# A change to a kernel

A Trainium2 kernel in raw Bass for eight cores. Each change is traced through the code before it is run; then its result is given, and at the end why.

## The inputs

From the reference program:

~~~python
D_MODEL = 2048
BATCH = 1
SEQ = 256
DEPTH = 1
GRID_W = 64
NA_HEADS = 16
NA_HEAD_DIM = 64
NA_WIDTH = NA_HEADS * NA_HEAD_DIM
NA_WIN_R = 8
NA_WIN_C = 16
GLA_HEADS = 4
GLA_DK = D_MODEL // (2 * GLA_HEADS)
GLA_DV = D_MODEL // GLA_HEADS
GLA_K = GLA_HEADS * GLA_DK
GLA_V = GLA_HEADS * GLA_DV
GLA_GATE_RANK = 16
GLA_TAU = 16.0
GLA_CHUNK = 64
PEER_HEADS = 8
PEER_NKEYS = 128
PEER_N = PEER_NKEYS * PEER_NKEYS
PEER_DKEY = 256
PEER_TOPK = 16
PEER_BLOCK = 128
PLE_DIM = 256
LN_EPS = 1e-5
DEEPNORM_ALPHA = (2.0 * DEPTH) ** 0.25
DEEPNORM_BETA = (8.0 * DEPTH) ** -0.25
IN_SPLITS = (NA_WIDTH, NA_WIDTH, NA_WIDTH, GLA_K, GLA_K, GLA_V, GLA_V, GLA_GATE_RANK, GLA_GATE_RANK, D_MODEL, D_MODEL)
IN_WIDTH = sum(IN_SPLITS)
IN_SPLIT_POINTS = tuple(int(c) for c in np.cumsum(IN_SPLITS)[:-1])
kernel_name = 'hybrid_natten_gla_peer_encoder'
_drawn_inputs = setup_inputs
def setup_inputs(seed: int = 0) -> dict:
    key = jax.random.key(seed)
    ks = jax.random.split(key, 25)
    def nrm(k, shape, scale):
        return jax.random.normal(k, shape, jnp.float32) * scale
    L, D = DEPTH, D_MODEL
    return {
        'x': nrm(ks[0], (BATCH, SEQ, D), 1.0),
        'p': nrm(ks[1], (L, BATCH, SEQ, PLE_DIM), 1.0),
        'ln_emb_g': 1.0 + nrm(ks[2], (D,), 0.02),
        'ln_emb_b': nrm(ks[3], (D,), 0.02),
        'w_in': nrm(ks[4], (L, D, IN_WIDTH), D ** -0.5),
        'b_in': nrm(ks[5], (L, IN_WIDTH), 0.01),
        'na_rpb': nrm(ks[6], (L, NA_HEADS, 2 * NA_WIN_R - 1, 2 * NA_WIN_C - 1), 0.1),
        'gla_gk_up_f': nrm(ks[7], (L, GLA_GATE_RANK, GLA_K), GLA_GATE_RANK ** -0.5),
        'gla_gk_bias_f': nrm(ks[8], (L, GLA_K), 0.01),
        'gla_gk_up_b': nrm(ks[9], (L, GLA_GATE_RANK, GLA_K), GLA_GATE_RANK ** -0.5),
        'gla_gk_bias_b': nrm(ks[10], (L, GLA_K), 0.01),
        'gla_norm_g': 1.0 + nrm(ks[11], (L, GLA_DV), 0.02),
        'w_proj_a': nrm(ks[12], (L, NA_WIDTH, D), NA_WIDTH ** -0.5),
        'w_proj_b': nrm(ks[13], (L, GLA_V, D), GLA_V ** -0.5),
        'w_out': nrm(ks[14], (L, D, D), DEEPNORM_BETA * D ** -0.5),
        'ln_a_g': 1.0 + nrm(ks[15], (L, D), 0.02),
        'ln_a_b': nrm(ks[16], (L, D), 0.02),
        'peer_wq': nrm(ks[17], (L, D, PEER_HEADS * PEER_DKEY), D ** -0.5),
        'peer_sub_keys': nrm(ks[18], (L, PEER_HEADS, 2, PEER_NKEYS, PEER_DKEY // 2), (PEER_DKEY // 2) ** -0.5),
        'peer_u': nrm(ks[19], (L, PEER_N, D), D ** -0.5),
        'peer_v': nrm(ks[20], (L, PEER_N, D), DEEPNORM_BETA),
        'w_ple': nrm(ks[21], (L, PLE_DIM, D), DEEPNORM_BETA * PLE_DIM ** -0.5),
        'w_ple_gate': nrm(ks[22], (L, D, D), D ** -0.5),
        'ln_b_g': 1.0 + nrm(ks[23], (L, D), 0.02),
        'ln_b_b': nrm(ks[24], (L, D), 0.02),
    }
def setup_inputs(seed=0):
    import zlib
    import numpy as np
    out = dict(_drawn_inputs(seed))
    spreads = {}
    factors = {'b_in': 2.969,
     'na_rpb': 2.956,
     'gla_gk_bias_f': 8.0,
     'gla_gk_bias_b': 8.0,
     'gla_norm_g': 3.68,
     'ln_b_g': 2.88,
     'ln_b_b': 2.837}
    for name, (base, spread) in spreads.items():
        noise = np.random.default_rng([zlib.crc32(name.encode()), seed]).standard_normal(out[name].shape)
        drawn = base * np.exp(spread * noise) if base else spread * noise
        out[name] = jnp.asarray(drawn.astype(out[name].dtype))
    for name, factor in factors.items():
        out[name] = (out[name] * factor).astype(out[name].dtype)
    return out
~~~

## The kernel

This version passes the check below. Parts that the changes do not touch are left out, as marked.

~~~python
from contextlib import ExitStack
import concourse.bass as bass
from concourse import mybir
CORES = 8
P = 128
D = 2048
T = 256
OWN = T // CORES
KC = D // P
FOLD = P // OWN
FW = D // FOLD
BLOCKS = T // P
NA_HEADS, NA_DIM, GRID_W, WIN_R, WIN_C = 16, 64, 64, 8, 16
NA_W = NA_HEADS * NA_DIM
GLA_HEADS, DK, DV, RANK, TAU = 4, 256, 512, 16, 16.0
GLA_K = GLA_HEADS * DK
KB = GLA_K // P
PEER_HEADS, NKEYS, TOPK = 8, 128, 16
HP = 2 * PEER_HEADS
SLOTS = PEER_HEADS * TOPK * OWN // P
PLE = 256
EPS = 1e-5
ALPHA = 2.0 ** 0.25
# ... lines 24 to 30 stand in the diff
C_GQ, C_GK = 3 * NA_W, 3 * NA_W + GLA_K
C_GV = C_GK + GLA_K
C_GG = C_GV + D
C_LR = C_GG + D
C_GA = C_LR + 2 * RANK
C_GB = C_GA + D
RING = 9
TILE = D
# ... lines 39 to 42 left out
TILES_OF = {"gq": 8, "nq": 8, "gk": 8, "nk": 8, "nv": 8, "gg": KC, "ga": KC, "gb": KC, "gv": KC, "pa": NA_W // P,
# ... lines 44 to 47 left out
def _stream():
    lights = [(m, k) for m in SPREAD for k in range(TILES_OF[m])]
    heavies = [(m, k) for m in HEAVY for k in range(TILES_OF[m])]
    order, done, share = [], 0, 0
# ... lines 52 to 56 left out
    for at, tile in ((2, ("rank", 0)), (4, ("up", 0)), (8, ("up", 1))):
        order.insert(at, tile)
    return order
STREAM = _stream()
AT = {tile: n for n, tile in enumerate(STREAM)}
DONE = {m: AT[m, n - 1] + 1 for m, n in TILES_OF.items()}
GATHERS = len(STREAM)
ROWS_RING = 6
# ... lines 65 to 72 stand in the diff
         ["pq_t", "key_scores", "b_sum", "b_var"])
SHORT_AT = {name: n for n, name in enumerate(SHORT)}
FOLDED = ["a_g", "a_b", "b_g", "b_b", "norm", "gg", "ga", "gb", "gv", "q"]
K_IDENT = 0
K_GROUP = K_IDENT + P
K_SAME = K_GROUP + P
K_TOKEN = K_SAME + P
K_MASK = K_TOKEN + OWN
# ... lines 81 to 88 stand in the diff
V_NV = V_NK + KB
V_RANK = V_NV + KB
V_COLS = V_RANK + 1
class Line:
    def __init__(self, eng, sem, nop=False):
        self.eng, self.sem, self.n, self.nop = eng, sem, 0, nop
    def step(self, ins):
        self.n += 1
        ins.then_inc(self.sem, 1)
        self.eng.wait_ge(self.sem, self.n)
        if self.nop:
            self.eng.nop(nofuse=True)
def encoder_layer(nc, x_in, consts, vectors, folded, na_bias, w_in, w_rank, decay_up,
# ... lines 102 to 104 left out
    with ExitStack() as ctx:
        def sb(name, cols, dt=F32):
            return ctx.enter_context(nc.sbuf_tensor(name, [P, cols], dt))
        def sem(name):
            return ctx.enter_context(nc.semaphore(name))
        ring = sb("weight_ring", RING * TILE)
        const = sb("constants", K_COLS)
        vec = sb("vector_table", V_COLS)
        fold = sb("folded_tables", 3 * FW)
        xn = sb("x_normed", BLOCKS * D)
        h_t = sb("h_features", KC * T)
        logs = sb("decay_logs", 2 * BLOCKS * GLA_K)
        decay = sb("decays", 2 * KB * DECAY_W)
        k_t = sb("keys_by_feature", KB * T)
        bias = sb("na_bias_table", 4 * NEAR)
        gq = sb("gla_q", DK)
        nq = sb("na_q", 256)
        gq_t = sb("gla_q_t", DK)
        nq_t = sb("na_q_t", 256)
        att = sb("gla_att", BLOCKS * P)
        att_b = sb("gla_att_back", BLOCKS * P)
        rank_t = sb("rank_t", T)
        y_t = sb("na_out_t", KB * OWN)
        row_sums = sb("att_row_sums", P)
        group_sums = sb("att_group_sums", P)
        h_own = sb("h_own", FW)
# ... lines 131 to 162 left out
        na_s = logs[:, 2 * NA_W:2 * NA_W + 4 * NEAR]
        na_pt = logs[:, 3 * NA_W:3 * NA_W + 5 * P]
        key_t = xn[:, 0:HP * NKEYS]
        rows = xn[:, D:2 * D]
# ... lines 167 to 187 left out
        def bank(n, a=0, b=FW, p0=0, p1=P):
            return ps[p0:p1, n * FW + a:n * FW + b]
# ... lines 190 to 193 left out
        iota = const[:, K_IOTA:K_IOTA + TOPK]
        iota_all = const[:, K_IOTA:K_IOTA + P]
        iota_tile = const[:, K_IOTA:K_IOTA + SLOTS]
        place = const[:, K_PLACE:K_PLACE + P]
        def mask(d):
# ... lines 199 to 207 stand in the diff
        def column(at):
            return vec[:, at:at + 1]
        def slot(pos, a=0, b=TILE, p0=0, p1=P):
            s = pos % RING * TILE
            return ring[p0:p1, s + a:s + b]
# ... lines 213 to 221 left out
        landed = [sem(f"tile_landed_{n}") for n in range(RING)]
        gathered = [sem(f"rows_gathered_{n}") for n in range(RING)]
        x_landed = [sem(f"x_landed_{n}") for n in range(2 * BLOCKS)]
        ident_landed, fold_landed, tables_landed, own_landed, keys_landed = (sem(n) for n in (
            "ident_landed", "folded_landed", "tables_landed", "own_landed", "keys_landed"))
        tile_used, hidden_done, rows_used = sem("tile_used"), sem("hidden_done"), sem("rows_used")
        consts_set = sem("consts_set")
        dve_line, act_line, top_line = sem("dve_line"), sem("act_line"), sem("top_line")
        emb_var, emb_std, emb_shift = sem("emb_var"), sem("emb_std"), sem("emb_shift")
        normed = [sem("normed_0"), sem("normed_1")]
# ... lines 232 to 237 stand in the diff
        heavy_act, heavy_dve = sem("all_tokens_taken_act"), sem("all_tokens_taken_dve")
        att_ready, sums_ready, shift_ready = sem("att_ready"), sem("row_sums_ready"), sem("att_shift_ready")
        gg_sig, a_sig, b_sig, rms_done = (sem(n) for n in ("gla_gate_sig", "sig_a_ready", "sig_b_ready", "rms_done"))
        na_max, na_exp, na_probs = sem("na_max"), sem("na_exp"), sem("na_probs")
        gains_done = sem("gains_done")
        merged, ln_square, h2_ready, out_ready = (sem(n) for n in (
            "merged", "ln_square", "h2_ready", "out_ready"))
        ple_sig, rest_ready, gates_shifted, gates_exp = (sem(n) for n in (
            "ple_sig", "residual2_ready", "gates_shifted", "gates_exp"))
        experts_ready, gelu_done, weights_ready = sem("experts_ready"), sem("gelu_done"), sem("expert_weights_ready")
        picks_coded, counted, held_ready, held_turned = (sem(n) for n in (
            "picks_coded", "experts_counted", "experts_held", "held_turned"))
        held_taken, picks_turned, picks_taken, ranked = (sem(n) for n in (
            "held_taken", "picks_turned", "picks_taken", "experts_ranked"))
        ranks_split, looked_up, lookup_taken, placed = (sem(n) for n in (
            "ranks_split", "ranks_looked_up", "lookup_taken", "picks_placed"))
        listed, once_ready, weights_placed, weights_moved = (sem(n) for n in (
            "experts_listed", "experts_once_ready", "weights_placed", "weights_moved"))
        out_stored = sem("out_stored")
        def short_bank(name):
            return 6 + SHORT_AT[name] % 2
        def wait_short(eng, name):
            eng.wait_ge(short_done, SHORT_AT[name] + 1)
        def wait_short_taken(eng, name):
            n = SHORT_AT[name]
            eng.wait_ge(short_taken[n % 2], n // 2 + 1)
# ... lines 264 to 267 left out
        def short_free(pe, name):
            n = SHORT_AT[name]
            emitted.append(name)
            assert len(emitted) == n + 1
            if n >= 2:
                pe.wait_ge(short_taken[n % 2], n // 2)
        block = ctx.enter_context(nc.Block())
        @block.sync
        def _(sp):
            def source(m, k):
                whole = {"pa": w_proj_a, "pb": w_proj_b, "wo": w_out, "wq": peer_wq, "pg": w_ple_gate, "ple": w_ple}
                if m in whole:
                    return slot(AT[m, k]), whole[m][k * P:(k + 1) * P, :]
# ... lines 281 to 288 stand in the diff
                for half in range(2):
                    a = tt * D + half * (D // 2)
                    sp.dma_start(xn[:, a:a + D // 2],
                                 x_in[2 * tt + half]).then_inc(x_landed[2 * tt + half], 16)
            for r in range(4):
                sp.dma_start(fold[32 * r:32 * r + FOLD, :], folded[r]).then_inc(fold_landed, 16)
            for pos, (m, k) in enumerate(STREAM):
                if (m, k) == ("up", 0):
                    sp.dma_start(const[:, K_SAME:K_COLS], consts[:, K_SAME:K_COLS]).then_inc(tables_landed, 16)
                if pos >= RING:
                    sp.wait_ge(tile_used, pos - RING + 1)
                dst, src = source(m, k)
                sp.dma_start(dst, src).then_inc(landed[pos % RING], 16)
            sp.wait_ge(out_ready, 1)
            sp.dma_start(out, tmp[:]).then_inc(out_stored, 16)
            sp.wait_ge(out_stored, 16)
        @block.gpsimd
        def _(pool):
# ... lines 307 to 312 stand in the diff
            for n in range(2 * SLOTS):
                g = n % SLOTS
                if n < SLOTS:
                    if n < ROWS_RING:
# ... lines 317 to 338 left out
        def _(pe):
            def mm(dst, lhs, rhs, start, stop):
                return pe.matmul(dst, lhs, rhs, start=start, stop=stop, skip_group_check=True)
# ... lines 342 to 344 left out
            def arrive(pos):
                pe.wait_ge(landed[pos % RING], 16 * (pos // RING + 1))
# ... lines 347 to 354 left out
            pe.wait_ge(feat_act, 4)
            pe.wait_ge(feat_dve, 4)
            pe.wait_ge(fold_landed, 16 * 4)
            pe.wait_ge(consts_set, 1)
# ... lines 359 to 366 stand in the diff
                    pe.wait_ge(rank_taken, 1)
                else:
# ... lines 369 to 378 stand in the diff
            def blocks_of(t):
                return lambda c: lambda k: t[:, k % 4 * P + k // 4 * OWN:k % 4 * P + (k // 4 + 1) * OWN]
            def light(m, k, lhs, table):
                pos, b = AT[m, k], LIGHT_BANK[m]
                wide = m not in ("gq", "nq")
                width = FW if wide else FW // 2
# ... lines 385 to 393 left out
                arrive(pos)
                last = k == TILES_OF[m] - 1
                for j in range(per):
                    for c in range(FOLD):
                        a = j * (D // 2) + c * width
# ... lines 399 to 404 stand in the diff
                    n = list(HEAVY).index(m)
                    if n > 0:
                        pe.wait_ge(heavy_act, n)
                        pe.wait_ge(heavy_dve, n)
                    else:
                        pe.wait_ge(z_abs, 2)
                arrive(pos)
                for j in range(2):
                    kk, last = 2 * k + j, k == 7 and j == 1
# ... lines 414 to 429 stand in the diff
                short_free(pe, name)
# ... lines 431 to 448 stand in the diff
                    for kb in range(2):
                        for h in range(GLA_HEADS):
                            a = (d * KB + 2 * h + kb) * DECAY_W
                            ins = mm(bank(b, d * T, (d + 1) * T, OWN * h, OWN * (h + 1)), decay[:, a + T:a + T + OWN],
                                     decay[:, a:a + T], kb == 0, kb == 1)
                ins.then_inc(short_done, 1)
            def att_turned():
                wait_short_taken(pe, "att")
# ... lines 457 to 462 left out
                ins.then_inc(short_done, 1)
            def att_row_sums():
# ... lines 465 to 468 left out
                ins.then_inc(short_done, 1)
            def att_of_h(n):
# ... lines 471 to 477 left out
                ins.then_inc(short_done, 1)
            def own_rows():
# ... lines 480 to 485 left out
                ins.then_inc(short_done, 1)
            def short_table(job, name):
                short_free(pe, job)
                spread(bank(short_bank(job)), name).then_inc(short_done, 1)
            def na_scores(e):
# ... lines 491 to 493 left out
                wait_short_taken(pe, "nq_t")
# ... lines 495 to 501 left out
                ins.then_inc(short_done, 1)
            def na_turn(jb):
# ... lines 504 to 516 left out
                ins.then_inc(short_done, 1)
            def na_values():
# ... lines 519 to 535 left out
                ins.then_inc(short_done, 1)
# ... lines 537 to 560 left out
            def rank_experts():
                pe.wait_ge(held_ready, 1)
                mm(bank(0, P, 2 * P), held, ident_b, True, True).then_inc(held_turned, 1)
                pe.wait_ge(held_taken, 1)
                mm(bank(0, 2 * P, 3 * P), held_t, above, True, False)
                mm(bank(0, 2 * P, 3 * P), above, total, False, True).then_inc(ranked, 1)
            def look_up():
                pe.wait_ge(ranks_split, 1)
                pe.wait_ge(picks_taken, OWN // 4)
                for n in range(OWN // 4):
                    if n >= 3:
                        pe.wait_ge(lookup_taken, n - 2)
                    for t in range(4):
                        dst = bank(1 + n % 3, t * P, (t + 1) * P)
# ... lines 575 to 590 left out
            def add_groups(name, col):
                short_free(pe, name)
                mm(bank(short_bank(name), 0, 1), same, small[:, col:col + 1], True, True).then_inc(short_done, 1)
# ... lines 594 to 598 left out
            def repeat_rows(c):
# ... lines 600 to 602 left out
                mm(bank(short_bank(name)), same[r, :], h2[r, :], True, True).then_inc(short_done, 1)
            def key_scores():
# ... lines 605 to 613 left out
                ins.then_inc(short_done, 1)
            def gq_turned():
                wait_light_taken(pe, "gq")
                turn("gq_t", gq, 2)
            def nq_turned():
                wait_light_taken(pe, "nq")
                turn("nq_t", nq, 2)
            def o_turned():
                wait_light_taken(pe, "gv")
                turn("o_t", tmp, 4)
            def pq_turned():
                wait_light_taken(pe, "wq")
# ... lines 626 to 633 stand in the diff
            after[first].append(gla_att)
            after[first + 1].append(att_turned)
            after[first + 2].append(own_rows)
            after[first + 5].append(att_row_sums)
            for n in range(KC // 4):
                after[first + 6 + n].append(lambda n=n: att_of_h(n))
            after[first + 10].append(lambda: short_table("norm", "norm"))
            first = AT["nk", 7] + 3
# ... lines 642 to 644 left out
            first = AT["nv", 7] + 2
# ... lines 646 to 708 left out
        def _(act):
            line = Line(act, act_line)
            def taken(name, ins):
                ins.then_inc(short_taken[SHORT_AT[name] % 2], 1)
# ... lines 713 to 716 left out
            for tt in range(BLOCKS):
                act.wait_ge(emb_var, tt + 1)
                act.activation(ln_sd[:, 2 * tt:2 * tt + 1], ln_mv[:, 2 * tt + 1:2 * tt + 2], ACT.Sqrt,
                               bias=eps[:]).then_inc(emb_std, 1)
                if tt == 0:
                    act.wait_ge(emb_shift, 1)
                    act.activation(xn[:, 0:D], xn[:, 0:D], ACT.Identity, scale=ln_sd[:, 1:2],
                                   bias=ln_shift[:]).then_inc(normed[0], 1)
            act.wait_ge(ident_landed, 32)
            for g in range(4):
                act.wait_ge(turned, g + 1)
                for c in (4 * g, 4 * g + 1):
                    ins = act.activation(h_t[:, c * T:(c + 1) * T], bank(c // 2, c % 2 * T, (c % 2 + 1) * T), ACT.Identity,
# ... lines 730 to 737 stand in the diff
                act.activation(logs_abs[:, d * half:(d + 1) * half], ps[:, 0:half], ACT.Abs).then_inc(z_abs, 1)
            act.wait_ge(z_abs, 2)
            for d in range(2):
                v = logs_abs[:, d * half:(d + 1) * half]
                ins = act.activation(v, v, ACT.Exp, scale=-1.0)
            line.step(ins)
            for d in range(2):
                v = logs_abs[:, d * half:(d + 1) * half]
                act.activation(v, v, ACT.Ln, bias=1.0).then_inc(log_done, 1)
            def take_light(m, dst, func, scale=1.0, width=FW):
                act.wait_ge(tile_used, DONE[m])
# ... lines 749 to 764 stand in the diff
                    o = fb % 2 * T
                    ins = act.activation(dst[:, fb * step:fb * step + tokens], bank(fb // 2, o, o + tokens),
                                         ACT.Identity, bias=column(at + fb))
                ins.then_inc(heavy_act, 1)
            copy_short("nq_t", nq_t[:], 0, 256)
            take_light("gg", tmp[:], ACT.Sigmoid).then_inc(gg_sig, 1)
# ... lines 771 to 788 left out
            act.activation(small[:, 5:6], small[:, 4:5], ACT.Sqrt, bias=eps[:], scale=1.0 / DV).then_inc(rms_done, 1)
            copy_short("o_t", t_a[:])
            act.wait_ge(tile_used, DONE["nv"])
            act.activation(na_v[:, 0:FW], bank(0), ACT.Copy).then_inc(heavy_act, 1)
            copy_short("m_t", t_b[:])
            def norm_spread(x):
                name = f"{x}_var"
                wait_short_taken(act, f"{x}_sum")
                act.activation(tmp[:], cur[:], ACT.Square, bias=small[:, 1:2], accum_out=small[:, 2:3]).then_inc(ln_square, 1)
# ... lines 798 to 809 left out
            act.activation(gate[:], gate[:], ACT.Exp).then_inc(gates_exp, 1)
            for n in range(OWN // 4):
                act.wait_ge(picks_turned, n + 1)
                act.activation(row_t[:, n * FW:(n + 1) * FW], bank(1 + n % 3), ACT.Copy).then_inc(picks_taken, 1)
            act.wait_ge(held_turned, 1)
            act.activation(held_t, bank(0, P, 2 * P), ACT.Copy).then_inc(held_taken, 1)
# ... lines 816 to 822 left out
            act.activation(by_tile[:, 0:16], bank(0).rearrange("p (t g) -> p t g", g=SLOTS), ACT.Copy).then_inc(weights_ready, 1)
            act.activation(small[:, 24:25], eps[:], ACT.Sqrt)
            norm_spread("b")
        @block.vector
        def _(dve):
            line = Line(dve, dve_line)
# ... lines 829 to 834 stand in the diff
                    if q % 2 == 0:
                        dve.wait_ge(x_landed[2 * tt + q // 2], 16)
                    ins = dve.bn_stats(ln_st[:, (tt * 4 + q) * 6:(tt * 4 + q + 1) * 6],
                                       xn[:, tt * D + q * FW:tt * D + (q + 1) * FW])
                line.step(ins)
# ... lines 840 to 842 left out
                if tt == 0:
                    dve.wait_ge(emb_var, 1)
                    dve.scalar_tensor_tensor(out=ln_shift[:], in0=ln_mv[:, 0:1], scalar=-1.0, in1=ln_sd[:, 1:2],
                                             op0=ALU.mult, op1=ALU.mult).then_inc(emb_shift, 1)
                else:
                    dve.wait_ge(emb_var, 2)
                    v = xn[:, tt * D:(tt + 1) * D]
                    dve.tensor_scalar(v, v, ln_mv[:, 2 * tt:2 * tt + 1], ln_sd[:, 2 * tt + 1:2 * tt + 2],
                                      ALU.subtract, ALU.mult).then_inc(normed[1], 1)
            dve.wait_ge(ident_landed, 32)
            for g in range(4):
# ... lines 854 to 857 left out
                ins.then_inc(feat_dve, 1)
            half = BLOCKS * GLA_K
            for d in range(2):
                dve.wait_ge(tile_used, AT["up", d] + 1)
                dve.tensor_scalar(logs[:, d * half:(d + 1) * half], ps[:, 0:half], 0.0, None, ALU.min).then_inc(z_min, 1)
            dve.wait_ge(z_min, 2)
            for d in range(2):
# ... lines 865 to 876 stand in the diff
                dve.wait_ge(tile_used, DONE[m])
                for fb in range(KB // 2, KB):
                    o = fb % 2 * T
                    ins = dve.tensor_scalar(dst[:, fb * step:fb * step + tokens], bank(fb // 2, o, o + tokens),
                                            column(at + fb), None, ALU.add)
# ... lines 882 to 898 left out
            wait_short(dve, "att")
            taken("att", dve.tensor_copy(tmp[:], bank(short_bank("att"))))
            wait_short(dve, "att_t")
# ... lines 902 to 909 left out
            wait_short_taken(dve, "att_t")
            dve.tensor_tensor(att[:], att[:], att_b[:], ALU.add).then_inc(att_ready, 1)
            wait_short(dve, "h_own")
            taken("h_own", dve.tensor_copy(h_own[:], bank(short_bank("h_own"))))
            wait_short(dve, "row_sums")
            taken("row_sums", dve.tensor_copy(row_sums[:], bank(short_bank("row_sums"), 0, P)))
            wait_short_taken(dve, "row_sums")
            p = folded_table("gv")[0]
            g = slice(p, p + FOLD)
            dve.tensor_tensor(group_sums[g, :], row_sums[g, :], group[g, :], ALU.mult).then_inc(sums_ready, 1)
# ... lines 920 to 931 left out
            taken("norm", dve.tensor_tensor(silu[:], silu[:], bank(short_bank("norm")), ALU.mult))
            dve.wait_ge(decayed, 1)
            take_heavy("nk", V_NK, k_t, T, NEAR)
            dve.wait_ge(own_landed, 16 * 2)
# ... lines 936 to 942 stand in the diff
            line.step(dve.tensor_reduce(small[:, 16:20], by_head, AX.X, ALU.max))
            dve.tensor_scalar(small[:, 8:12], small[:, 16:20], -1.0, None, ALU.mult).then_inc(na_max, 1)
            dve.wait_ge(na_exp, 1)
            line.step(dve.reciprocal(small[:, 20:24], small[:, 12:16]))
            dve.tensor_tensor(by_head, by_head, small[:, 20:24].unsqueeze(2).to_broadcast([P, 4, NEAR]),
                              ALU.mult).then_inc(na_probs, 1)
# ... lines 949 to 956 left out
            dve.wait_ge(tile_used, DONE["nv"])
            dve.tensor_copy(na_v[:, FW:NA_W + FAR_V], ps[:, FW:NA_W + FAR_V]).then_inc(heavy_dve, 1)
# ... lines 959 to 961 left out
            shift = vec[:, V_NV:V_NV + KB].rearrange("p (c b) -> p b c", b=2).unsqueeze(3).to_broadcast([P, 2, FOLD, OWN])
# ... lines 963 to 973 left out
            dve.tensor_tensor(cur[:], cur[:], sig_a[:], ALU.add).then_inc(merged, 1)
            def layer_norm(x, n, gain, shift, dst, done):
# ... lines 976 to 985 left out
                dve.scalar_tensor_tensor(out=dst[:], in0=cur[:], scalar=small[:, 7:8], in1=bank(shift),
                                         op0=ALU.mult, op1=ALU.add).then_inc(done, 1)
            dve.wait_ge(tile_used, DONE["wo"])
            wait_short_taken(dve, "h_own")
# ... lines 990 to 1024 left out
            for ab in range(2):
                r = ranks_f[:, ab * 2 * TOPK:(ab + 1) * 2 * TOPK].unsqueeze(2).to_broadcast([P, 2 * TOPK, TOPK])
                top.step(dve.tensor_tensor(matched, r, iota.unsqueeze(1).to_broadcast([P, 2 * TOPK, TOPK]), ALU.is_equal))
                for hh in range(2):
                    at = (2 * hh + ab) * TOPK
# ... lines 1030 to 1033 left out
            dve.scalar_tensor_tensor(out=experts[:], in0=row_col[:, 0:2 * TOPK], scalar=float(NKEYS),
                                     in1=row_col[:, 2 * TOPK:4 * TOPK], op0=ALU.mult, op1=ALU.add).then_inc(experts_ready, 1)
# ... lines 1036 to 1055 left out
            def hold_experts():
# ... lines 1057 to 1059 left out
                dve.tensor_scalar(total, ones[:], small[:, 26:27], None, ALU.mult).then_inc(held_ready, 1)
# ... lines 1061 to 1067 left out
            def take_ranks(n):
# ... lines 1069 to 1071 left out
                for t in range(4):
                    at = 4 * n + t
# ... lines 1074 to 1084 left out
            tiles = by_token(tile_of, 2 * SLOTS)
# ... lines 1086 to 1095 left out
            def take_list():
# ... lines 1097 to 1102 left out
                dve.scalar_tensor_tensor(out=experts_v[:], in0=spare_p, scalar=0.25, in1=rank_p, op0=ALU.add,
                                         op1=ALU.add).then_inc(once_ready, 1)
            code_picks()
            wait_short_taken(dve, f"rows{FOLD - 2}")
            wait_short_taken(dve, f"rows{FOLD - 1}")
# ... lines 1108 to 1113 left out
            def expert_weights():
# ... lines 1115 to 1118 left out
                dve.tensor_tensor(by_token(tile_w, SLOTS), tiles[:, :, SLOTS:2 * SLOTS], spread_by(w_p, SLOTS),
                                  ALU.mult).then_inc(weights_placed, 1)
# ... lines 1121 to 1137 left out
            dve.wait_ge(rows_used, SLOTS)
            ins = dve.scalar_tensor_tensor(out=cur[:], in0=rest[:], scalar=1.0, in1=bank(LIGHT_BANK["y"]),
                                           op0=ALU.mult, op1=ALU.add, accum_out=small[:, 0:1])
            light_out("y", ins)
# ... lines 1142 to 1159 stand in the diff
    c[:, K_SAME:K_SAME + P] = p % OWN == q % OWN
    c[:, K_GROUP:K_GROUP + P] = p % 32 == q // OWN
    c[:, K_TOKEN:K_TOKEN + OWN] = p % OWN == np.arange(OWN)[None]
    c[:, K_IOTA:K_IOTA + P] = q
    k = np.arange(P)
# ... lines 1165 to 1199 stand in the diff
              "gg": b[C_GG:C_GG + D], "ga": b[C_GA:C_GA + D], "gb": b[C_GB:C_GB + D], "gv": b[C_GV:C_GV + D], "q": q}
    folded = np.zeros((4, FOLD, 3 * FW), b.dtype)
    for n, name in enumerate(FOLDED):
        folded[n % 4, :, n // 4 * FW:(n // 4 + 1) * FW] = tables[name].reshape(FOLD, FW)
    tiles = []
    for m, at in IN_COLS.items():
# ... lines 1206 to 1224 stand in the diff
    dr = kr[None] - qr[:, None] + WIN_R - 1
# ... lines 1226 to 1232 stand in the diff
    import numpy as np
    import concourse.bacc as bacc
    from concourse.bass_utils import run_bass_kernel_spmd
    a = {n: np.asarray(v) for n, v in inputs.items()}
    shared = {n: np.ascontiguousarray(v) for n, v in _shared(a).items()}
    maps = [{**shared, **{n: np.ascontiguousarray(v) for n, v in _of_core(a, c).items()}} for c in range(CORES)]
    nc = bacc.Bacc("TRN2", target_bir_lowering=False, num_devices=CORES)
    args = {n: nc.dram_tensor(n, v.shape, mybir.dt.from_np(v.dtype), kind="ExternalInput").ap()
            for n, v in maps[0].items()}
# ... lines 1242 to 1246 stand in the diff
~~~

## The check

Each version is built for the chip and then run in the instruction-level simulator with its race detector on. The run must end, and the outputs must be finite and agree with the reference within bounds. A version can fail by a data race, a semaphore race, a deadlock, NaN or inf, wrong values, a read of memory that it has not written, or a refusal by the build. The simulator fills memory that was never written with NaN and refuses most reads of bytes that still belong to an earlier tile.

## Change 1, to the kernel above

~~~diff
--- before.py
+++ after.py
@@ -24,7 +24,8 @@
 LOWEST = -3.0e38
 MASKED = -1.0e30
 DECAY_W = T + OWN
-NEAR = T // GRID_W * (OWN + WIN_C // 2)
+NEAR_COLS = OWN + WIN_C // 2
+NEAR = T // GRID_W * NEAR_COLS
 FAR = NEAR - P
 FAR_V = NA_W // FOLD
 C_NQ, C_NK, C_NV = 0, NA_W, 2 * NA_W
@@ -65,8 +66,7 @@
 LIGHT = SPREAD + LATE + ("y",)
 LIGHT_AT = {m: n for n, m in enumerate(LIGHT)}
 LIGHT_BANK = {m: 4 + n % 2 for n, m in enumerate(LIGHT)}
-SHORT = ([f"decay{n}" for n in range(2 * KB)] +
-         ["gq_t", "nq_t", "att", "att_t", "h_own", "row_sums"] +
+SHORT = (["gq_t", "nq_t", "att", "att_t", "h_own", "row_sums"] +
          [f"att_h{n}" for n in range(KC // 4)] +
          ["norm", "na_s0", "na_s1", "na_p0", "na_p1", "o_t", "na_out", "na_out_t", "m_t", "a_sum", "a_var", "h2_t"] +
          [f"rows{n}" for n in range(FOLD)] +
@@ -81,8 +81,7 @@
 K_IOTA = K_MASK + 2 * BLOCKS * OWN
 K_PLACE = K_IOTA + P
 K_PART = K_PLACE + P
-K_SUMS = K_PART + 1
-K_COLS = K_SUMS + BLOCKS * 2 * DECAY_W
+K_COLS = K_PART + 1
 V_GAIN, V_SHIFT = 0, KC
 V_GK = 2 * KC
 V_NK = V_GK + KB
@@ -199,9 +198,15 @@
             a = K_MASK + d * BLOCKS * OWN
             m = const[:, a:a + BLOCKS * OWN].rearrange("p (j i) -> p j i", j=BLOCKS)
             return m.unsqueeze(2).to_broadcast([P, BLOCKS, GLA_HEADS, OWN])
-        def decay_sums(tb, d):
-            a = K_SUMS + (tb * 2 + d) * DECAY_W
-            return const[:, a:a + DECAY_W]
+        def near_of(k):
+            return logs[:, k * P:(k + 1) * P]
+        def far_of(k):
+            a = 2688 + k * FAR if k < 12 else 3712 + (k - 12) * FAR
+            return logs[:, a:a + FAR]
+        def decay_by_block(d):
+            return decay[:, d * KB * DECAY_W:(d + 1) * KB * DECAY_W].rearrange("p (f c) -> p f c", c=DECAY_W)
+        def scanned_by_block(d):
+            return logs[:, d * KB * T:(d + 1) * KB * T].rearrange("p (f t) -> p f t", t=T)
         def folded_table(name, a=0, b=FW):
             n = FOLDED.index(name)
             return 32 * (n % 4), n // 4 * FW + a, n // 4 * FW + b
@@ -232,6 +237,8 @@
         turned, feat_act, feat_dve = sem("x_turned"), sem("features_act"), sem("features_dve")
         rank_taken, z_min, z_abs = (sem(n) for n in ("rank_taken", "z_min", "z_abs"))
         log_done, logs_ready, decayed = sem("log_done"), sem("logs_ready"), sem("decayed")
+        logs_scanned, exponents_ready, decay_taken = sem("logs_scanned"), sem("exponents_ready"), sem("decay_taken")
+        same_run_set, near_ready = sem("same_run_set"), sem("near_ready")
         short_done = sem("short_done")
         short_taken = [sem("short_taken_6"), sem("short_taken_7")]
         light_taken = [sem("light_taken_4"), sem("light_taken_5")]
@@ -281,8 +288,8 @@
                 if m in IN_AT:
                     return slot(AT[m, k]), w_in[IN_AT[m] + k]
                 if m == "rank":
-                    return slot(AT[m, k], 0, KC * 64), w_rank
-                return slot(AT[m, k], 0, GLA_K, 32 * k, 32 * (k + 1)), decay_up[k]
+                    return slot(AT[m, k], 0, KC * 2 * RANK), w_rank
+                return slot(AT[m, k], 0, GLA_K, 32 * k, 32 * k + RANK + 1), decay_up[k]
             sp.dma_start(const[:, 0:K_SAME], consts[:, 0:K_SAME]).then_inc(ident_landed, 16)
             sp.dma_start(vec[:], vectors).then_inc(ident_landed, 16)
             for tt in range(BLOCKS):
@@ -307,6 +314,14 @@
             pool.wait_ge(tile_used, AT["gk", 0])
             pool.dma_start(bias[:], na_bias).then_inc(own_landed, 16)
             pool.dma_start(p_own[:], p_t).then_inc(own_landed, 16)
+            pool.wait_ge(decay_taken, 5)
+            pool.wait_ge(feat_act, 4)
+            pool.wait_ge(feat_dve, 4)
+            for k in range(KC):
+                h = h_t[:, k * T:(k + 1) * T].rearrange("p (r c) -> p r c", c=GRID_W)
+                pool.tensor_copy(near_of(k).rearrange("p (r c) -> p r c", c=OWN), h[:, :, 0:OWN])
+                ins = pool.tensor_copy(far_of(k).rearrange("p (r c) -> p r c", c=NEAR_COLS - OWN), h[:, :, OWN:NEAR_COLS])
+            ins.then_inc(near_ready, 1)
             wait_short(pool, f"att_h{KC // 4 - 1}")
             pool.dma_start(key_t, keys).then_inc(keys_landed, 16)
             pool.wait_ge(experts_ready, 1)
@@ -359,8 +374,10 @@
             def low_rank():
                 arrive(AT["rank", 0])
                 for k in range(KC):
-                    ins = mm(bank(0, 0, T, 0, 64), slot(AT["rank", 0], k * 64, (k + 1) * 64), h_t[:, k * T:(k + 1) * T],
-                             k == 0, k == KC - 1)
+                    for d in range(2):
+                        a = (2 * k + d) * RANK
+                        ins = mm(bank(0, 0, T, 32 * d, 32 * d + RANK), slot(AT["rank", 0], a, a + RANK),
+                                 h_t[:, k * T:(k + 1) * T], k == 0, k == KC - 1)
                 ins.then_inc(tile_used, 1)
             def expand(d):
                 if d == 0:
@@ -369,10 +386,10 @@
                     pe.wait_ge(z_abs, 1)
                 arrive(AT["up", d])
                 r = slice(32 * d, 32 * d + RANK + 1)
-                for tb in range(BLOCKS):
-                    for n in range(2):
-                        ins = mm(bank(2 * tb + n), rank_t[r, tb * P:(tb + 1) * P],
-                                 slot(AT["up", d], n * FW, (n + 1) * FW, r.start, r.stop), True, True)
+                for fb in range(KB):
+                    o = fb % 2 * T
+                    ins = mm(bank(fb // 2, o, o + T), slot(AT["up", d], fb * P, (fb + 1) * P, r.start, r.stop), rank_t[r, :],
+                             True, True)
                 ins.then_inc(tile_used, 1)
             def own_columns(c):
                 return lambda k: h_t[:, k * T:k * T + OWN]
@@ -399,6 +416,10 @@
                         ins = mm(bank(b, 0, width, OWN * c, OWN * (c + 1)), lhs(c)(per * k + j), slot(pos, a, a + width),
                                  table is None and k == 0, last and j == per - 1)
                 ins.then_inc(tile_used, 1)
+            def by_row(kk):
+                return h_t[:, kk * T:(kk + 1) * T].rearrange("p (r c) -> p r c", c=GRID_W)
+            def by_near(t):
+                return t.rearrange("p (r c) -> p r c", c=NEAR_COLS)
             def heavy(m, k):
                 pos, tokens = AT[m, k], HEAVY[m]
                 if k == 0:
@@ -414,16 +435,19 @@
                     if m == "nv":
                         for n in range(2):
                             a = j * (D // 2) + n * FW
-                            mm(bank(n), h_t[:, kk * T:kk * T + P], slot(pos, a, a + FW), kk == 0, last)
+                            mm(bank(n), near_of(kk), slot(pos, a, a + FW), kk == 0, last)
                         for q in range(FOLD):
                             a = j * (D // 2) + q * FAR_V
-                            ins = mm(bank(2, 0, FAR_V, FAR * q, FAR * (q + 1)), h_t[:, kk * T + P:kk * T + NEAR],
+                            ins = mm(bank(2, 0, FAR_V, FAR * q, FAR * (q + 1)), far_of(kk),
                                      slot(pos, a, a + FAR_V), kk == 0, last)
                         continue
                     for fb in range(KB):
                         a, o = j * (D // 2) + fb * P, fb % 2 * T
-                        ins = mm(bank(fb // 2, o, o + tokens), slot(pos, a, a + P), h_t[:, kk * T:kk * T + tokens],
-                                 kk == 0 and fb % 2 == 0, last)
+                        if m == "nk":
+                            dst, src = by_near(bank(fb // 2, o, o + tokens)), by_row(kk)[:, :, 0:NEAR_COLS]
+                        else:
+                            dst, src = bank(fb // 2, o, o + tokens), h_t[:, kk * T:kk * T + tokens]
+                        ins = mm(dst, slot(pos, a, a + P), src, kk == 0 and fb % 2 == 0, last)
                 ins.then_inc(tile_used, 1)
             def turn(name, src, blocks, dst=None):
                 b = short_bank(name)
@@ -431,18 +455,9 @@
                 for n in range(blocks):
                     ins = pe.transpose(bank(b, n * P, (n + 1) * P), src[:, n * P:(n + 1) * P], ident)
                 ins.then_inc(short_done, 1)
-            def decay_exponents(n):
-                d, fb = n // KB, n % KB
-                name = f"decay{n}"
-                pe.wait_ge(logs_ready, 2)
-                pe.wait_ge(tables_landed, 16)
-                short_free(pe, name)
-                for tb in range(BLOCKS):
-                    a = (d * BLOCKS + tb) * GLA_K + fb * P
-                    ins = mm(bank(short_bank(name), 0, DECAY_W), logs[:, a:a + P], decay_sums(tb, d), tb == 0, tb == BLOCKS - 1)
-                ins.then_inc(short_done, 1)
             def gla_att():
                 pe.wait_ge(decayed, 1)
+                pe.wait_ge(tables_landed, 16)
                 b = short_bank("att")
                 short_free(pe, "att")
                 for d in range(2):
@@ -626,8 +641,6 @@
                 turn("pq_t", tmp, 4)
             after = {n: [] for n in range(len(STREAM))}
             first = AT["up", 1] + 6
-            for n in range(2 * KB):
-                after[first + n].append(lambda n=n: decay_exponents(n))
             after[first + 2 * KB].append(gq_turned)
             after[first + 2 * KB + 1].append(nq_turned)
             first = AT["gk", 7] + 8
@@ -730,8 +743,10 @@
                                          scale=column(V_GAIN + c), bias=column(V_SHIFT + c))
                 ins.then_inc(feat_act, 1)
             act.wait_ge(tile_used, AT["rank", 0] + 1)
-            act.activation(rank_t[0:64, :], bank(0, 0, T, 0, 64), ACT.Identity,
-                           bias=vec[0:64, V_RANK:V_RANK + 1]).then_inc(rank_taken, 1)
+            for d in range(2):
+                r = slice(32 * d, 32 * d + RANK)
+                ins = act.activation(rank_t[r, :], bank(0, 0, T, r.start, r.stop), ACT.Identity, bias=vec[r, V_RANK:V_RANK + 1])
+            ins.then_inc(rank_taken, 1)
             half = BLOCKS * GLA_K
             for d in range(2):
                 act.wait_ge(z_min, d + 1)
@@ -749,16 +764,21 @@
                 return act.activation(dst, bank(LIGHT_BANK[m], 0, width), func, scale=scale)
             def light_out(m, ins):
                 ins.then_inc(light_taken[LIGHT_AT[m] % 2], 1)
-            act.wait_ge(logs_ready, 2)
-            for n in range(2 * KB):
-                name = f"decay{n}"
-                wait_short(act, name)
-                taken(name, act.activation(decay[:, n * DECAY_W:(n + 1) * DECAY_W], bank(short_bank(name), 0, DECAY_W),
-                                           ACT.Exp, scale=1.0 / TAU))
-                if n == 2:
-                    light_out("gq", take_light("gq", gq[:], ACT.Copy, width=256))
-                if n == 10:
-                    light_out("nq", take_light("nq", nq[:], ACT.Copy, scale=NA_DIM ** -0.5, width=256))
+            light_out("gq", take_light("gq", gq[:], ACT.Copy, width=256))
+            from_own, to_end = (decay_by_block(d) for d in range(2))
+            sum_own, sum_end = (scanned_by_block(d) for d in range(2))
+            act.wait_ge(logs_scanned, 1)
+            act.activation(from_own[:, :, 0:OWN], sum_own[:, :, 0:OWN], ACT.Exp, scale=-1.0 / TAU)
+            act.activation(from_own[:, :, T:DECAY_W], sum_own[:, :, 0:OWN], ACT.Exp, scale=1.0 / TAU).then_inc(decay_taken, 1)
+            act.wait_ge(exponents_ready, 1)
+            act.activation(from_own[:, :, OWN:T], from_own[:, :, OWN:T], ACT.Exp, scale=1.0 / TAU).then_inc(decay_taken, 1)
+            act.wait_ge(logs_scanned, 2)
+            act.activation(to_end[:, :, OWN + 1:T], sum_end[:, :, OWN:T - 1], ACT.Exp, scale=1.0 / TAU).then_inc(decay_taken, 1)
+            act.wait_ge(exponents_ready, 2)
+            act.activation(to_end[:, :, T:DECAY_W], to_end[:, :, 0:OWN], ACT.Exp, scale=-1.0 / TAU).then_inc(decay_taken, 1)
+            act.wait_ge(decay_taken, 4)
+            act.activation(to_end[:, :, 0:OWN], to_end[:, :, 0:OWN], ACT.Exp, scale=1.0 / TAU).then_inc(decay_taken, 1)
+            light_out("nq", take_light("nq", nq[:], ACT.Copy, scale=NA_DIM ** -0.5, width=256))
             def take_heavy(m, at, dst, step, tokens):
                 act.wait_ge(tile_used, DONE[m])
                 for fb in range(KB // 2):
@@ -829,6 +849,11 @@
             def taken(name, ins):
                 ins.then_inc(short_taken[SHORT_AT[name] % 2], 1)
             dve.memset(ones[:], 1.0)
+            dve.memset(rank_t[:], 1.0)
+            runs = k_t[:].rearrange("p (f t) -> p f t", t=T)
+            line.step(dve.memset(k_t[:], 1.0))
+            dve.memset(runs[:, :, 0:1], 0.0)
+            dve.memset(runs[:, :, OWN:OWN + 1], 0.0).then_inc(same_run_set, 1)
             dve.memset(eps[:], EPS).then_inc(consts_set, 1)
             for tt in range(BLOCKS):
                 for q in range(4):
@@ -865,12 +890,27 @@
                 dve.wait_ge(log_done, d + 1)
                 v = logs[:, d * half:(d + 1) * half]
                 dve.tensor_tensor(v, v, logs_abs[:, d * half:(d + 1) * half], ALU.subtract).then_inc(logs_ready, 1)
+            dve.wait_ge(same_run_set, 1)
+            for d in range(2):
+                dve.wait_ge(logs_ready, d + 1)
+                v = logs[:, d * half:(d + 1) * half]
+                dve.tensor_tensor_scan(v, k_t[:], v, 0.0, ALU.mult, ALU.add).then_inc(logs_scanned, 1)
+            from_own, to_end = (decay_by_block(d) for d in range(2))
+            sum_own, sum_end = (scanned_by_block(d) for d in range(2))
+            dve.wait_ge(logs_scanned, 1)
+            dve.tensor_tensor(from_own[:, :, OWN:T], sum_own[:, :, T - 1:T].to_broadcast([P, KB, T - OWN]), sum_own[:, :, OWN:T],
+                              ALU.subtract).then_inc(exponents_ready, 1)
+            dve.wait_ge(logs_scanned, 2)
+            dve.tensor_scalar(to_end[:, :, 0:1], sum_end[:, :, OWN - 1:OWN], -1.0, None, ALU.mult)
+            dve.tensor_tensor(to_end[:, :, 1:OWN], sum_end[:, :, 0:OWN - 1], sum_end[:, :, OWN - 1:OWN].to_broadcast([P, KB, OWN - 1]),
+                              ALU.subtract).then_inc(exponents_ready, 1)
+            dve.memset(to_end[:, :, OWN:OWN + 1], 1.0)
             wait_short(dve, "gq_t")
             ins = dve.tensor_copy(gq_t[:], bank(short_bank("gq_t"), 0, 256))
             taken("gq_t", ins)
             wait_short_taken(dve, "gq_t")
-            wait_short_taken(dve, f"decay{2 * KB - 2}")
-            wait_short_taken(dve, f"decay{2 * KB - 1}")
+            dve.wait_ge(decay_taken, 5)
+            dve.wait_ge(tables_landed, 16)
             def light_out(m, ins):
                 ins.then_inc(light_taken[LIGHT_AT[m] % 2], 1)
             def take_heavy(m, at, dst, step, tokens):
@@ -936,7 +976,12 @@
             for e in range(2):
                 name, s = f"na_s{e}", slice(2 * e * NEAR, 2 * (e + 1) * NEAR)
                 wait_short(dve, name)
-                taken(name, dve.tensor_tensor(na_s[:, s], bank(short_bank(name), 0, 2 * NEAR), bias[:, s], ALU.add))
+                scores_of = bank(short_bank(name), 0, 2 * NEAR).rearrange("p (g r c) -> p g r c", g=2, c=NEAR_COLS)
+                for a, b, u, z in ((0, P, 0, OWN), (P, NEAR, OWN, NEAR_COLS)):
+                    dst, shift = (t[:, s].rearrange("p (g j) -> p g j", g=2)[:, :, a:b].rearrange("p g (r c) -> p g r c", c=z - u)
+                                  for t in (na_s, bias))
+                    ins = dve.tensor_tensor(dst, scores_of[:, :, :, u:z], shift, ALU.add)
+                taken(name, ins)
             wait_short_taken(dve, "na_s0")
             wait_short_taken(dve, "na_s1")
             by_head = na_s.rearrange("p (g j) -> p g j", g=4)
@@ -1142,18 +1187,17 @@
             layer_norm("b", 2, 2, 3, tmp, out_ready)
 def _own_tokens(core):
     import numpy as np
-    own = np.arange(core * OWN, (core + 1) * OWN)
+    first = core * OWN
+    down = first % GRID_W >= GRID_W // 2
+    order = (first + OWN - 1 - np.arange(T) if down else first + np.arange(T)) % T
+    own, near = order[:OWN], order.reshape(T // GRID_W, GRID_W)[:, :NEAR_COLS]
+    near = np.concatenate([near[:, :OWN].ravel(), near[:, OWN:].ravel()])
     start = np.clip(own % GRID_W - WIN_C // 2, 0, GRID_W - WIN_C)
-    col = np.arange(T) % GRID_W
-    near = (col >= start.min()) & (col < start.min() + NEAR * GRID_W // T)
-    assert near[own].all() and start.max() + WIN_C <= start.min() + NEAR * GRID_W // T
-    far = ~near
-    near[own] = False
-    return own, np.concatenate([own, np.flatnonzero(near), np.flatnonzero(far)])
+    assert start.min() >= near.min() % GRID_W and start.max() + WIN_C - 1 <= near.max() % GRID_W
+    return own, order, near, down
 def _constants(core):
     import numpy as np
-    own, order = _own_tokens(core)
-    first, last = own[0], own[-1]
+    own, order, _, down = _own_tokens(core)
     c = np.zeros((P, K_COLS), np.float32)
     p, q = np.arange(P)[:, None], np.arange(P)[None]
     c[:, K_IDENT:K_IDENT + P] = p == q
@@ -1165,35 +1209,13 @@
     c[:, K_PLACE + 8 * (k % 16) + (k // 16 + k % 16 // 2) % 8] = k
     c[:, K_PART] = k
     seen = np.stack([order[:, None] <= own[None], order[:, None] > own[None]])
+    seen = seen[::-1] if down else seen
     c[:, K_MASK:K_MASK + 2 * BLOCKS * OWN] = (
         seen.reshape(2, BLOCKS, P, OWN).transpose(2, 0, 1, 3).reshape(P, -1))
-    t, j = order[:, None], order[None]
-    sums = np.zeros((2, T, DECAY_W), np.float32)
-    sums[0, :, :T] = ((j < t) & (t < first)).astype(np.float32) - ((first <= t) & (t <= j) & (j <= last))
-    sums[1, :, :T] = ((last < t) & (t < j)).astype(np.float32) - ((j <= t) & (t <= last) & (j >= first))
-    i = own[None]
-    sums[0, :, T:] = (first <= t) & (t <= i)
-    sums[1, :, T:] = (i <= t) & (t <= last)
-    c[:, K_SUMS:] = sums.reshape(2, BLOCKS, P, DECAY_W).transpose(2, 1, 0, 3).reshape(P, -1)
     return c
 def _shared(a):
     import numpy as np
     w, b = a["w_in"][0], a["b_in"][0]
-    w_rank = np.zeros((D, 64), w.dtype)
-    up = np.zeros((2, 32, GLA_K), w.dtype)
-    vectors = np.zeros((P, V_COLS), b.dtype)
-    for d, x in enumerate(("f", "b")):
-        at = C_LR + d * RANK
-        w_rank[:, 32 * d:32 * d + RANK] = w[:, at:at + RANK]
-        vectors[32 * d:32 * d + RANK, V_RANK] = b[at:at + RANK]
-        vectors[32 * d + RANK, V_RANK] = 1.0
-        up[d, :RANK] = a["gla_gk_up_" + x][0]
-        up[d, RANK] = a["gla_gk_bias_" + x][0]
-    vectors[:, V_GAIN:V_GAIN + KC] = a["ln_emb_g"].reshape(KC, P).T
-    vectors[:, V_SHIFT:V_SHIFT + KC] = a["ln_emb_b"].reshape(KC, P).T
-    vectors[:, V_GK:V_GK + KB] = b[C_GK:C_GK + GLA_K].reshape(KB, P).T
-    vectors[:, V_NK:V_NK + KB] = b[C_NK:C_NK + NA_W].reshape(KB, P).T
-    vectors[:, V_NV:V_NV + KB] = b[C_NV:C_NV + NA_W].reshape(KB, P).T
     q = np.concatenate([b[C_GQ:C_GQ + GLA_K].reshape(FOLD, -1), b[C_NQ:C_NQ + NA_W].reshape(FOLD, -1)], axis=1)
     tables = {"a_g": a["ln_a_g"], "a_b": a["ln_a_b"],
               "b_g": a["ln_b_g"], "b_b": a["ln_b_b"], "norm": np.tile(a["gla_norm_g"].reshape(-1), FOLD),
@@ -1206,19 +1228,17 @@
         rows = D // TILES_OF[m] // P
         cols = D // rows
         tiles.append(w[:, at:at + cols].reshape(TILES_OF[m], rows, P, cols).transpose(0, 2, 1, 3).reshape(-1, P, D))
-    return {"vectors": vectors, "folded": folded, "w_in": np.concatenate(tiles),
-            "w_rank": w_rank.reshape(KC, P, 64).transpose(1, 0, 2).reshape(P, KC * 64), "decay_up": up,
+    return {"folded": folded, "w_in": np.concatenate(tiles),
             "w_proj_a": a["w_proj_a"][0], "w_proj_b": a["w_proj_b"][0], "w_out": a["w_out"][0], "w_ple": a["w_ple"][0],
             "peer_wq": a["peer_wq"][0], "w_ple_gate": a["w_ple_gate"][0],
             "keys": a["peer_sub_keys"][0].reshape(HP, NKEYS, P).transpose(2, 0, 1).reshape(P, HP * NKEYS),
             "peer_u": a["peer_u"][0], "peer_v": a["peer_v"][0]}
 def _of_core(a, core):
     import numpy as np
-    own, order = _own_tokens(core)
+    own, order, near, down = _own_tokens(core)
     x = a["x"][0]
     n_rows = T // GRID_W
     assert n_rows <= WIN_R
-    near = order[:NEAR]
     qr, qc, kr, kc = own // GRID_W, own % GRID_W, near // GRID_W, near % GRID_W
     start = np.clip(qc - WIN_C // 2, 0, GRID_W - WIN_C)
     seen = (kc[None] >= start[:, None]) & (kc[None] < start[:, None] + WIN_C)
@@ -1226,7 +1246,24 @@
     dc = np.where(seen, kc[None] - qc[:, None] + WIN_C - 1, 0)
     table = np.where(seen[None], a["na_rpb"][0][:, dr, dc], np.float32(MASKED)).astype(x.dtype)
     table = table.reshape(FOLD, 2, 2, OWN, NEAR).transpose(0, 3, 2, 1, 4).reshape(P, 4 * NEAR)
-    return {"x_in": x[order].reshape(BLOCKS, P, 2, D // 2).transpose(0, 2, 1, 3).reshape(2 * BLOCKS, P, D // 2),
+    w, b = a["w_in"][0], a["b_in"][0]
+    w_rank = np.zeros((D, 2 * RANK), w.dtype)
+    up = np.zeros((2, RANK + 1, GLA_K), w.dtype)
+    vectors = np.zeros((P, V_COLS), b.dtype)
+    for d, name in enumerate(("b", "f") if down else ("f", "b")):
+        at = C_LR + (name == "b") * RANK
+        w_rank[:, RANK * d:RANK * (d + 1)] = w[:, at:at + RANK]
+        vectors[32 * d:32 * d + RANK, V_RANK] = b[at:at + RANK]
+        up[d, :RANK] = a["gla_gk_up_" + name][0]
+        up[d, RANK] = a["gla_gk_bias_" + name][0]
+    vectors[:, V_GAIN:V_GAIN + KC] = a["ln_emb_g"].reshape(KC, P).T
+    vectors[:, V_SHIFT:V_SHIFT + KC] = a["ln_emb_b"].reshape(KC, P).T
+    vectors[:, V_GK:V_GK + KB] = b[C_GK:C_GK + GLA_K].reshape(KB, P).T
+    vectors[:, V_NK:V_NK + KB] = b[C_NK:C_NK + NA_W].reshape(KB, P).T
+    vectors[:, V_NV:V_NV + KB] = b[C_NV:C_NV + NA_W].reshape(KB, P).T
+    return {"vectors": vectors, "decay_up": up,
+            "w_rank": w_rank.reshape(KC, P, 2 * RANK).transpose(1, 0, 2).reshape(P, KC * 2 * RANK),
+            "x_in": x[order].reshape(BLOCKS, P, 2, D // 2).transpose(0, 2, 1, 3).reshape(2 * BLOCKS, P, D // 2),
             "consts": _constants(core), "na_bias": table,
             "p_t": a["p"][0, 0][own].T.reshape(PLE // P, P, OWN).transpose(1, 0, 2).reshape(P, PLE // P * OWN)}
 def kernel(**inputs):
@@ -1242,5 +1279,7 @@
     out = nc.dram_tensor("out", (P, FW), mybir.dt.float32, kind="ExternalOutput").ap()
     encoder_layer(nc, out=out, **args)
     r = run_bass_kernel_spmd(nc, maps, core_ids=list(range(CORES)))
-    rows = [np.asarray(r.results[c]["out"]).reshape(FOLD, OWN, FW).transpose(1, 0, 2).reshape(OWN, D) for c in range(CORES)]
-    return np.concatenate(rows).reshape(1, T, D)
+    y = np.zeros((T, D), np.float32)
+    for c in range(CORES):
+        y[_own_tokens(c)[0]] = np.asarray(r.results[c]["out"]).reshape(FOLD, OWN, FW).transpose(1, 0, 2).reshape(OWN, D)
+    return y.reshape(1, T, D)
~~~

### Trace

1. Hunks in order.
- NEAR_COLS = 40, so NEAR = 4*40 = 160, FAR = 32, FAR_V = 256.
- SHORT loses 16 decay jobs (an even number, so bank parity 6/7 is kept). K_SUMS is dropped.
- New views: `near_of`, `far_of` over `logs`; `decay_by_block`, `scanned_by_block`.
- New semaphores: logs_scanned, exponents_ready, decay_taken, same_run_set, near_ready.
- SP: smaller rank tile (512 columns) and up tile (17 rows). Pool: waits, then 32 copies from h_t into logs, then an increment.
- PE: low_rank in two quadrants of bank 0; expand gives features by tokens; nk reads 40 columns of each row; nv reads `near_of` and `far_of`; decay_exponents is removed; gla_att gains a tables_landed wait.
- ACT: rank_t by 16 rows; decays from scans. DVE: memsets of rank_t and k_t, scans, exponents, strided na_s.
- Host: rotated or reversed token order, f/b swap, scatter of the output.

2. Low rank. k=0: d=0 writes bank 0 partitions 0..15 from slot columns 0..15; d=1 writes 32..47 from columns 16..31. k=15, d=1 reads columns 496..511, the end of the tile. Do the two open groups clear each other? The Trainium skill's PSUM page makes the zero region bank x 32-partition quadrant, and 0..15 and 32..47 lie in different quadrants. They do not.

3. Who writes rank_t row 16 and row 48, read by `rank_t[r, :]` with r = 0..16 and 32..48? `dve.memset(rank_t[:], 1.0)` precedes the `consts_set` increment. PE waits consts_set before low_rank, and ACT waits for the rank tile, so memset, activation and matmul are ordered. The bias row of `up` meets 1.0.

4. Expand. fb=0 goes to bank 0 columns 0..255, fb=1 to bank 0 256..511, fb=7 to bank 3 256..511. Each has start and stop, so clearing the bank's bits loses no data. `ps[:, 0:2048]` is then fb*256 + t, which matches `scanned_by_block` with T = 256.

5. Scan. k_t holds 1.0 except for zeros at t = 0 and t = 32 of each run. `line.step` orders the full memset before the two narrow ones; same_run_set sits on the last one of a FIFO engine. state = k*state + v gives S[0..31] inclusive, restarting at 32. Both scans wait logs_ready. The later overwrite of k_t by the ACT half of take_heavy comes after ACT has waited for logs_scanned 2; the DVE half follows decay_taken 5. The mask is safe while in use.

6. Decay values, d=0. Own keys get exp(-S[t]/TAU), own queries exp(S[t]/TAU), far keys exp((S[255]-S[t])/TAU), the sum over positions t+1..255. For tokens before own these are exactly the tokens between key and own, as the old table had; the others are masked by `seen`.
d=1: to_end[0] = -S[31] and to_end[j] = S[j-1]-S[31], which is minus the sum j..31. Queries take exp of its negative, keys exp of it, far keys exp(S[t-1]), and position 32 is 1.0. This equals the old sums[1]. All far exponents are at most 0.

7. Ordering of those. ACT reads DVE's exponents after exponents_ready 1 and 2. decay_taken rises 1, 2, 3, 4; the in-place rewrite of to_end[0:32] waits for 4, the reader of the same columns, and makes 5. DVE waits for 5. The memset of column 32 comes before that wait on DVE. The increment of `decayed` is in left-out lines, and is not judged.

8. Reversed cores. first = 32: columns run 63 down to 24, and start.min is 24, so the assert holds. first = 0: columns 0..39, last needed column 23+15 = 38. With f and b weights swapped, d=0 sums positions j+1..i, which are tokens i..j-1, the backward formula; `seen[::-1]` moves the diagonal with the forward pass. The output goes to `y[_own_tokens(c)[0]]`, in own's order. Values hold.

9. nk and scores. nk writes a [P, 4, 40] destination from a [P, 4, 40] source. `scores_of` is (g, r, c) with c = 40; columns 0..31 go to na_s 0..127 as r*32+c, columns 32..39 to 128..159 as r*8+c. This is the host's `near` order, used for the bias too. Only one input is in PSUM.

10. Pool copies. near_of(0) = logs 0..127, near_of(15) = 1920..2047; far_of(0) = 2688..2719, far_of(11) ends at 3072, far_of(12) starts at 3712, far_of(15) ends at 3840. na_s is 2048..2687 and na_pt 3072..3711, so those are disjoint. Do the copies overwrite scans still being read? Pool waits decay_taken 5; ACT reached it after exponents_ready 2, which lies after every DVE read of logs. Those reads are finished. Both operands are SBUF, legal on GpSimd.

11. Who waits for these copies? The last copy does `ins.then_inc(near_ready, 1)`. The reader is PE: `mm(bank(n), near_of(kk), slot(pos, a, a + FW), ...)` and `far_of(kk)`. heavy("nv", 0) waits `heavy_act, n`, `heavy_dve, n`, then `arrive(pos)`. heavy_act and heavy_dve come from ACT and DVE evacuations, landed from SP's weight DMA. near_ready is a name new in this diff, and the diff holds it only in its creation and in Pool's increment. Unprinted lines are unchanged, so they cannot name it.

12. Could another chain order them? PE waits for DVE and ACT, whose printed waits before nv include decay_taken, logs_scanned, short jobs and own_landed. Pool's own_landed DMAs are issued before the copies begin. The next Pool signal after the copies is keys_landed, behind `wait_short(pool, att_h3)`, for the keys; PE's key_scores is near the end of SHORT, after wq and long after the nv products. No printed edge runs from the copies to an nv matmul. Program order on Pool gives PE nothing, and the engines are unsynchronized.

13. What would be seen? The bytes of logs 0..2047 hold finished scans, so a too early read is of written memory, not NaN. The accesses are nevertheless a Pool write and a PE read of the same SBUF bytes with nothing between them. The same gap holds the other way for any later write of these columns, which only waits for PE.

14. Other waits. Removing decay jobs also removes both waits on their short_taken; decay_taken 5 replaces them. ACT takes gq before the scans and nq after; PE's gq and nq turns wait for those, while DVE's scans need neither, so no cycle. `const` tables gain tables_landed waits on DVE and, in gla_att, on PE. Nothing here fails.

15. Weighing. The arithmetic, layouts and decay chain hold. The single fault is near_ready, raised and never awaited, leaving nv's stationary reads unordered with Pool's copies. It is present on every schedule for a detector that follows semaphores, even if the copies happen to finish in time. Wrong values would be the second symptom. The forecast is a data race on `logs`.

Verdict before the run: it fails with a data race (chance of passing: 4 in 100).

### Result

The version failed with a data race.

~~~text
RaceCondition: Single-core race (core 0)
READ(decay_logs) without proper synchronization with prior op WRITE(decay_logs) which is Pool instruction #7, but this READ is only synchronized with Pool instructions through #4.
Prior Instruction I-427 :  PL TensorCopy wait:S[features_dve]>=4 out=[dt.float32@decay_logs_set:[[4096, 128], [1, 128]]] in=[dt.float32@h_features_set:[[4096, 128], [64, 4], [1, 32]]] 
Current Instruction I-1599 :  PE Matmult wait:S[tile_landed_4]>=160 out=[dt.float32@psum_set:[[4096, 128], [1, 512]]] in=[dt.float32@weight_ring_set+8192:[[18432, 128], [1, 512]], dt.float32@decay_logs_set:[[4096, 128], [1, 128]]] start_tensor_calc=True stop_tensor_calc=False tile_size=(128, 128) tile_position=(0, 0) 
~~~

## Trying a fix

Step 11 found it: I-1599 is the nv product reading `near_of(0)`, I-427 is Pool's first `tensor_copy` into `decay_logs` (#7), and PE is ordered only through Pool's #4. PE has to await `near_ready` once before the first nv product, which covers every `near_of` and `far_of` read.

~~~diff
--- before.py
+++ after.py
@@ -430,4 +430,6 @@
                     else:
                         pe.wait_ge(z_abs, 2)
+                    if m == "nv":
+                        pe.wait_ge(near_ready, 1)
                 arrive(pos)
                 for j in range(2):
~~~

`near_ready` rises on the last of the 32 Pool copies, so the count 1 covers all of them. Pool's waits before the copies need `tile_used`, the features and `decay_taken` 5, none of which depends on nv, so no cycle is visible. Later writers of these columns that wait for PE then follow the copies too. The remaining risk is a second fault in left-out uses of `logs` or in values after nv, which the stop hid. Chance of passing: 88 in 100.

The patched version passed the check.

The run confirms that one wait for `near_ready` 1 before nv's first product orders Pool's copies for PE and brings no deadlock; the patched version was not run on a chip. It cures the fault and keeps the change. It gives up overlap: nv's first product needs only `near_of(0)`, yet waits for all 32 copies. Counted increments with a wait at each `kk` would be finer, at the cost of more waits.

## Why change 1 failed

The deciding rule is in the Trainium skill's overview: engines run independently and are ordered only by semaphores. Before the change PE read `h_t[:, kk * T:kk * T + P]` directly, behind its own waits for `feat_act` 4 and `feat_dve` 4; those waits stayed, but they cover the producers of `h_t`, not Pool's copies. A chip run has the same hazard: PE may read old scan sums. How often it would was not run.

The trace in hindsight. Step 11 decided it, and step 12 rightly found no other printed chain. Step 13's remark on later writes of these columns rests on left-out lines; the patched version raised no report there. Step 7 leaves `decayed` open for the same reason, and the patched version, which keeps those lines, passed. The layout, scan and reversed-order arithmetic of steps 4 to 9 is consistent with the patched version's correct values.

To carry over. When an operand moves from a buffer that its reader already waits for to a copy made by another engine, look for a wait before the first read, on the copy's own semaphore or on a signal that is ordered after the copy; an increment alone orders nothing.
